# Two residual mixer blocks with streamed weights, attention and gated feed-forward

A Trainium2 kernel in raw Bass, and a series of changes to it. Each change is traced through the code, then its result is given.

The kernel runs two blocks as a sequence of weight-streaming phases listed in `PHASES`, each with a number of iterations, chunks per iteration and chunks per output group. For every chunk the sync engine loads `raw`, the scalar engine makes `w_hi` with `high`, the vector engine makes `w_lo`, with `low` for all but the first two chunks, and the tensor engine multiplies both parts into banks of `ps`. `high` and `low` run `SPLIT` = 2 chunks ahead of the multiplication, and a step table `at` places other work after them in chosen chunks. The vector engine evacuates each group and raises `banks_read`; norms go through squares on the scalar engine, `sum_squares` on the vector engine, a matmul into `bank(7)` and a square root. All order between engines comes from counted semaphores, so each engine's program order decides whether every count can be reached.

## The inputs

The reference program's inputs, by name, type and shape:

~~~text
x: float32 [1, 256, 2048]
p: float32 [1, 1, 256, 256]
ln_mix_pre: float32 [1, 2048]
w_in: float32 [1, 2048, 7168]
lb_logits: float32 [1, 1024]
hgrn_norm: float32 [1, 1024]
w_out: float32 [1, 2048, 2048]
ln_mix_post: float32 [1, 2048]
ln_ffn_pre: float32 [1, 2048]
w_up: float32 [1, 2048, 11264]
conv_w: float32 [1, 3, 11264]
conv_b: float32 [1, 11264]
w_down: float32 [1, 5632, 2048]
ln_ffn_post: float32 [1, 2048]
w_pe: float32 [1, 256, 2048]
w_pg: float32 [1, 2048, 2048]
p_2: float32 [1, 1, 256, 256]
w_in_2: float32 [1, 2048, 5120]
w_out_2: float32 [1, 2048, 2048]
attn_norm_g_2: float32 [1, 2048]
ffn_norm_g_2: float32 [1, 2048]
final_norm_g_2: float32 [2048]
lambda_q1_2: float32 [1, 128]
lambda_k1_2: float32 [1, 128]
lambda_q2_2: float32 [1, 128]
lambda_k2_2: float32 [1, 128]
subln_g_2: float32 [1, 256]
rel_bias_2: float32 [32, 4]
gmlp_ln_g_2: float32 [1, 1024]
gmlp_ln_b_2: float32 [1, 1024]
gmlp_ws_2: float32 [1, 8, 128, 128]
gmlp_b_2: float32 [1, 8, 128]
ffn_w1_2: float32 [1, 2048, 5632]
ffn_w3_2: float32 [1, 2048, 5632]
ffn_w2_2: float32 [1, 5632, 2048]
pl_w_up_2: float32 [1, 256, 2048]
pl_w_gate_2: float32 [1, 2048, 2048]
~~~

## The kernel

This version passes the check below. Parts that the changes do not touch are left out, as marked.

~~~python
from contextlib import ExitStack
import concourse.bass as bass
import numpy as np
from concourse import mybir
ALU = mybir.AluOpType
ACT = mybir.ActivationFunctionType
AX = mybir.AxisListType
F32 = mybir.dt.float32
F32R = mybir.dt.float32r
U32 = mybir.dt.uint32
P = 128
S = 256
D = 2048
KT = D // P
FF = 5632
FT = FF // P
CH = 2048
HH = 8
CHUNK = 64
EPS = 1e-6
NEG = -1e30
BUCKETS, MAX_DIST = 32, 128
LOG_SPLIT = 2.0 ** -63
LAM_INIT = 0.8 - 0.6 * float(np.exp(-0.3 * 0))
PHASES = [("in1", 7, 8, 4), ("out1", 2, 8, 4), ("up", 11, 8, 4), ("down1", 2, 22, 11),
          ("pe1", 1, 2, 1), ("pg1", 2, 8, 4), ("in2", 5, 8, 4), ("out2", 2, 8, 4),
          ("glu", 11, 8, 4), ("down2", 2, 22, 11), ("pe2", 1, 2, 1), ("pg2", 2, 8, 4)]
RAW = 4
SPLIT = 2
ROW_TILES = [[("ln_mix_pre", 16), ("ln_mix_post", 16), ("ln_ffn_pre", 16), ("ln_ffn_post", 16),
# ... lines 31 to 33 left out
def bucket_runs():
    half, exact = BUCKETS // 2, BUCKETS // 4
    rel = np.arange(-(S - 1), P)
    n = np.abs(rel)
    ratio = np.maximum(n, 1).astype(np.float32) / np.float32(exact)
    grown = np.log(ratio) / np.float32(np.log(MAX_DIST / exact)) * np.float32(half - exact)
    large = np.minimum(exact + grown.astype(np.int32), half - 1)
    bucket = np.where(rel > 0, half, 0) + np.where(n < exact, n, large)
    edges = [0] + [c for c in range(1, len(rel)) if bucket[c] != bucket[c - 1]] + [len(rel)]
    return [(int(bucket[a]), a, b) for a, b in zip(edges, edges[1:])]
# ... lines 44 to 61 left out
def two_blocks_program(nc: bass.Bass, t: dict, out: bass.AP):
    plan = stream_plan()
    ctx = ExitStack()
    with ctx:
        def sb(name, shape, dt=F32):
            return ctx.enter_context(nc.sbuf_tensor(name, shape, dt))
        sems = {}
        def sem(name):
            if name not in sems:
                sems[name] = ctx.enter_context(nc.semaphore(name))
            return sems[name]
# ... lines 73 to 76 left out
        with nc.sbuf_tensor("xa_work", [P, KT * 2 * S], F32) as xa_work:
            pass
        xa = sb("xa", [P, KT, 2 * S], F32R)
        with nc.sbuf_tensor("g_work", [P, FT * 2 * S], F32) as g_work:
# ... lines 81 to 90 left out
        with nc.sbuf_tensor("ff_out1", [P, 4, S], F32) as ff_out1:
# ... lines 92 to 97 left out
        ps = ctx.enter_context(nc.psum_tensor("ps", [P, 8, 512], F32))
        bias_dram = nc.dram_tensor("bias_rows", (4, 512), F32, kind="Internal").ap()
        col = {}
        at = 0
        for rows in ROW_TILES:
            for name, n in rows:
                col[name] = at
                at += n
        def c_of(name, first, n):
            return cols[:, col[name] + first:col[name] + first + n]
        def gw(a, n):
            return g_work[:, a:a + n]
        def xw(a, n):
            return xa_work[:, a:a + n]
        def tiles(ap):
            return ap.rearrange("p (k t) -> p k t", t=S)
        def over_tokens(c, n):
            return c.rearrange("p (k o) -> p k o", o=1).broadcast_to([P, n, S])
        def over_tiles(row, n):
            return row.rearrange("p (o t) -> p o t", o=1).broadcast_to([P, n, S])
# ... lines 118 to 148 left out
        NPH = [name for name, *_ in PHASES]
        block = ctx.enter_context(nc.Block())
        def chunk_no(ph, i, j):
            return plan[ph]["chunk"] + i * plan[ph]["body"] + j
        def iterations(eng, ph, body, peel=0, unroll=False):
            n = plan[ph]["iters"]
            if unroll or n - peel < 2:
                for i in range(n):
                    body(i)
                return
            for i in range(peel):
                body(i)
            with eng.Fori(peel, n) as i:
                body(i)
        @block.sync
        def _(sp):
            def weight(w, k0, nk, c0, n):
                return w.rearrange("(k p) n -> p k n", p=P)[:, k0:k0 + nk, bass.ds(c0, n)]
            def load(ph, i, j, src):
                pl = plan[ph]
                s = j % RAW
                c = chunk_no(ph, i, j)
                first = ph == "in1" and isinstance(i, int) and i == 0 and j < RAW
                if not first:
                    sp.wait_ge(sem("w_lo_ready"), c - pl["back"][j] + 1)
                k = src.shape[1]
                sp.dma_start(raw[s][:, :].rearrange("p (k n) -> p k n", k=k), src).then_inc(sem(f"raw_landed{s}"), 16)
            def columns(ph, mats, width, kts=KT):
                def body(i):
                    for j in range(plan[ph]["body"]):
                        if ph == "in1" and isinstance(i, int) and j < SPLIT:
                            continue
                        gr, q = divmod(j, kts // 4)
                        w = mats[gr]
                        load(ph, i, j, weight(w[0], 4 * q, 4, i * width + w[1], 512))
                iterations(sp, ph, body, peel=1 if ph == "in1" else 0)
            def embedding(ph, w):
                for j in range(2):
                    load(ph, 0, j, weight(w, 0, 2, 1024 * j, 1024))
# ... lines 188 to 207 left out
            columns("down1", [(t["w_down"][0], 0), (t["w_down"][0], 512)], 1024, kts=FT)
            sp.wait_ge(sem("up_product"), plan["up"]["iters"])
            sp.dma_start(p_in.rearrange("p (a d) -> p a d", a=2),
                         t["p"][0, 0].rearrange("(a p) d -> p a d", p=P)).then_inc(sem("p_landed"), 16)
# ... lines 212 to 222 left out
            columns("down2", [(t["ffn_w2_2"][0], 0), (t["ffn_w2_2"][0], 512)], 1024, kts=FT)
            sp.wait_ge(sem("glu_product"), plan["glu"]["iters"])
            sp.dma_start(p_in.rearrange("p (a d) -> p a d", a=2),
                         t["p_2"][0, 0].rearrange("(a p) d -> p a d", p=P)).then_inc(sem("p_landed"), 16)
# ... lines 227 to 233 left out
        Z_GROUPS = {"in1": 14, "in2": 10}
        ATT_SCALE = float(P) ** -0.5
        hf = h[:, :, :].rearrange("p k t -> p (k t)")
        g_high = g[:, FT - KT:FT, :]
        PREPS = {"in1": (hf, "ln_mix_pre", gw(12288, 4096), xa), "out1": (gw(0, 4096), None, None, xa),
# ... lines 239 to 241 left out
        FACTOR = {ph: 4 * n for n, ph in enumerate(PREPS)}
        def bank(n, k=1):
            return ps[:, n:n + k, :].rearrange("p b c -> p (b c)")
        def read(ph):
            return sem("banks_read"), plan[ph]["group"] + 4
        def h_added(ph, n):
            return sem("banks_read"), plan[ph]["group"] + n + 1
        def halves(gr):
            return ps[:, 4 * gr:4 * gr + 4, :]
        @block.gpsimd
        def _(pool):
            n_pool = [0]
            def then(ins):
                n_pool[0] += 1
                ins.then_inc(sem("pool_order"), 1)
                pool.wait_ge(sem("pool_order"), n_pool[0])
# ... lines 258 to 287 left out
            def feed_forward(ph):
                val = ff_out[1] if ph == "up" else ff_sum[1]
                prod = ff_sum[0]
                def body(i):
                    pool.wait_ge(sem(f"{ph}_gate_ready"), i + 1)
                    if ph == "up":
                        pool.wait_ge(sem("up_conv1"), i * 8 + 8)
                    else:
# ... lines 296 to 302 left out
                iterations(pool, ph, body)
            feed_forward("up")
            pool.wait_ge(sem("pg1_added"), 4)
            then(pool.memset(flip, 0.0))
# ... lines 307 to 314 left out
        def _(act):
            A = nc.scalar.activation
            def high(ph, i, j):
                pl = plan[ph]
                s = j % RAW
                if j >= pl["body"]:
                    s, i, j = j - pl["body"], i + 1, j - pl["body"]
                c = chunk_no(ph, i, j)
                act.wait_ge(sem(f"raw_landed{s}"), (i * pl["uses"][s] + (pl["used"][s] + j // RAW + 1)) * 16)
                if not (ph == "in1" and isinstance(i, int) and i == 0 and j < SPLIT):
                    act.wait_ge(sem("chunks_multiplied"), c - SPLIT + 1)
                A(w_hi[j % SPLIT][:, :], raw[s][:, :], ACT.Copy).then_inc(sem("w_hi_ready"), 1)
# ... lines 327 to 329 left out
            def square(src):
                n = squared[0]
                if n >= 2:
                    act.wait_ge(sem("squares_summed"), n - 1)
                squared[0] += 1
                A(ff_sum[n % 2][:, :, :], src, ACT.Square).then_inc(sem("squared"), 1)
            def roots(b=7):
                norms[0] += 1
                act.wait_ge(sem("token_sums"), norms[0])
                A(root[:, :], bank(b)[:, 0:S], ACT.Sqrt, bias=eps[:, 0:1], scale=1.0 / D).then_inc(sem("rooted"), 1)
            def high_part(x, q, src):
                A(x[:, 4 * q:4 * q + 4, 0:S], src, ACT.Copy).then_inc(sem("factor_high"), 1)
            def parts(ph, ready=None):
                src, gain, tmp, x = PREPS[ph]
                if ready is not None:
                    act.wait_ge(*ready)
                for q in range(4):
                    if gain:
                        scaled[0] += 1
                        act.wait_ge(sem("factor_scaled"), scaled[0])
                    high_part(x, q, tiles((tmp if gain else src)[:, q * 1024:(q + 1) * 1024]))
            def first(f):
                return lambda i: f() if isinstance(i, int) and i == 0 else None
            def stream(ph, at=None, peel=0, unroll=False):
                at = at or {}
                last = ph == NPH[-1]
                def body(i):
                    for j in range(plan[ph]["body"]):
                        if not (last and i == plan[ph]["iters"] - 1 and j + SPLIT >= plan[ph]["body"]):
                            high(ph, i, j + SPLIT)
                        if j in at:
                            at[j](i)
                iterations(act, ph, body, peel=peel, unroll=last or unroll)
            high("in1", 0, 0)
            high("in1", 0, 1)
# ... lines 365 to 375 left out
            A(lam[:, 2:4], lam[:, 0:2], ACT.Exp).then_inc(sem("lam_exp"), 1)
            stream("in1", {1: first(roots)}, peel=1)
            act.wait_ge(sem("in1_evacuated"), 14)
            A(z[:, 2048:4096], z[:, 2048:4096], ACT.Sigmoid).then_inc(sem("f_sigmoid"), 1)
# ... lines 380 to 397 left out
                row = p0[:, n, :] if n < 8 else p1[:, n - 8, :]
                A(row, row, ACT.Exp, bias=stat[:, n:n + 1]).then_inc(sem("att_exp"), 1)
            act.wait_ge(sem("att_transposed"), 1)
            A(pt_att[:, 0:1536], bank(0, 3), ACT.Copy).then_inc(sem("att_probs_copied"), 1)
            parts("out1", (sem("mixed1_ready"), 1))
            def square_outputs(ph, y, per):
                def at(gr):
                    def f(i):
                        n = 2 * i + gr
                        act.wait_ge(sem("banks_read"), plan[ph]["group"] + n + 1)
                        square(tiles(y)[:, 4 * n:4 * n + 4, :])
                    return f
                return {per - 1: at(0), 2 * per - 1: at(1)}
            stream("out1", square_outputs("out1", y1, 4), unroll=True)
            roots()
            for q in range(4):
                scaled[0] += 1
                act.wait_ge(sem("factor_scaled"), scaled[0])
                high_part(xa, q, tiles(PREPS["up"][2])[:, 4 * q:4 * q + 4, :])
            for q in range(4):
                square(tiles(hf)[:, 4 * q:4 * q + 4, :])
            def affine(ph, gr):
                def f(i):
                    act.wait_ge(sem(f"{ph}_summed{gr}"), i + 1)
                    for n in range(4):
                        c = i * 4 + (44 * gr + n)
                        A(ff_out[gr][:, n, :], ff_sum[gr][:, n, :], ACT.Identity,
                          bias=cols[:, bass.ds(c + col["conv_b"], 1)],
                          scale=cols[:, bass.ds(c + col["conv_w2"], 1)]).then_inc(sem(f"{ph}_tap{gr}"), 1)
                return f
            def gelu_gate(i):
                act.wait_ge(sem("up_conv0"), i * 8 + 8)
                A(ff_out[0][:, :, :], ff_out[0][:, :, :], ACT.Gelu_apprx_tanh).then_inc(sem("up_gate_ready"), 1)
            def silu_gate(i):
                act.wait_ge(sem("glu_summed0"), i + 1)
                A(ff_out[0][:, :, :], ff_sum[0][:, :, :], ACT.Silu).then_inc(sem("glu_gate_ready"), 1)
            def product_high(ph, i):
                act.wait_ge(sem(f"{ph}_product"), i + 1)
                A(g[:, bass.ds(i * 4, 4), 0:S] if not isinstance(i, int) else g[:, 4 * i:4 * i + 4, 0:S],
                  ff_sum[0][:, :, :], ACT.Copy).then_inc(sem(f"{ph}_high"), 1)
            def earlier_high(ph):
                def f(i):
                    if not (isinstance(i, int) and i == 0):
                        product_high(ph, i - 1)
                return f
            def both(f, f2):
                return lambda i: (f(i), f2(i))
            stream("up", {1: first(roots), 2: earlier_high("up"), 3: affine("up", 0), 5: gelu_gate, 7: affine("up", 1)}, peel=1)
            product_high("up", 10)
            stream("down1", square_outputs("down1", y2, 11), unroll=True)
            def embed(n):
                act.wait_ge(sem("p_transposed"), n)
                A(p_x[:, :, 0:S], tiles(bank(0)), ACT.Copy).then_inc(sem("p_high"), 1)
            embed(1)
            roots()
            for q in range(4):
                act.wait_ge(sem("h_ready"), q + 5)
                high_part(xa, q, tiles(hf)[:, 4 * q:4 * q + 4, :])
                if q < 2:
                    high("pe1", 0, q + SPLIT)
            def gated(ph, next_ph):
                def sigmoid(n):
                    act.wait_ge(sem("banks_read"), plan[ph]["group"] + n + 1)
                    A(ff_out[n % 2][:, :, :], ff_sum[n % 2][:, :, :], ACT.Sigmoid).then_inc(sem(f"{ph}_sigmoid"), 1)
                def after(n):
                    act.wait_ge(sem(f"{ph}_added"), n + 1)
                    square(tiles(hf)[:, 4 * n:4 * n + 4, :])
                    if next_ph:
                        scaled[0] += 1
                        act.wait_ge(sem("factor_scaled"), scaled[0])
                        high_part(PREPS[next_ph][3], n, ff_out[n % 2][:, :, :])
                at = {3: lambda i: sigmoid(2 * i), 4: lambda i: after(2 * i), 7: lambda i: sigmoid(2 * i + 1),
                      0: lambda i: after(2 * i - 1) if i else None}
                stream(ph, at, unroll=True)
                after(3)
            gated("pg1", "in2")
            stream("in2", {1: first(roots)}, peel=1)
            act.wait_ge(sem("ws_transposed"), 1)
            A(gw(11264, 1024), bank(0, 2), ACT.Copy).then_inc(sem("ws_ready"), 1)
            act.wait_ge(sem("bias_flipped"), 1)
            A(gw(10240, 1024), bank(2, 2), ACT.Copy).then_inc(sem("bias_flipped"), 1)
            act.wait_ge(sem("in2_evacuated"), 10)
            A(gw(6144, 4096), gw(6144, 4096), ACT.Gelu_apprx_tanh).then_inc(sem("ug_gelu"), 1)
            act.wait_ge(sem("v2_transposed"), 1)
            A(xw(4608, 2048), bank(4, 4), ACT.Copy).then_inc(sem("v2_tokens"), 1)
            for n in range(16):
                act.wait_ge(sem("diff_max"), n // 8 + 1)
# ... lines 485 to 500 left out
            parts("out2", (sem("mixed2_ready"), 1))
            def added(ph, next_ph, per, stats):
                def after(n):
                    if stats:
                        act.wait_ge(*h_added(ph, n))
                        square(tiles(hf)[:, 4 * n:4 * n + 4, :])
                        scaled[0] += 1
                        act.wait_ge(sem("factor_scaled"), scaled[0])
                        high_part(PREPS[next_ph][3], n, ff_out[n % 2][:, :, :])
                    else:
                        act.wait_ge(*h_added(ph, n))
                        high_part(PREPS[next_ph][3], n, tiles(hf)[:, 4 * n:4 * n + 4, :])
                stream(ph, {per - 1: lambda i: after(2 * i), 2 * per - 1: lambda i: after(2 * i + 1)}, unroll=True)
            added("out2", "glu", 4, True)
            stream("glu", {1: first(roots), 2: earlier_high("glu"), 4: silu_gate}, peel=1)
            product_high("glu", 10)
            added("down2", "pg2", 11, False)
            embed(2)
            for j in range(2):
                high("pe2", 0, j + SPLIT)
            gated("pg2", None)
            roots()
            for b in range(8):
                act.wait_ge(sem("y_transposed"), b + 1)
                A(gw(512 * b, 512), bank(b), ACT.Copy).then_inc(sem("out_rows"), 1)
        @block.tensor
        def _(pe):
            mm = nc.tensor.matmul
            norms = [0]
            def rms_sum(ph):
                norms[0] += 1
                if plan[ph]["group"]:
                    pe.wait_ge(sem("banks_read"), plan[ph]["group"])
                pe.wait_ge(sem("squares_summed"), 4 * norms[0])
                mm(bank(7)[:, 0:S], ones[:, :], part[:, :], start=True, stop=True).then_inc(sem("token_sums"), 1)
            def stream(ph, x, ready=None, norm=False):
                pl = plan[ph]
                per = pl["per"]
                name, base = ready
                def body(i):
                    for j in range(pl["body"]):
                        gr, q = divmod(j, per)
                        if norm and isinstance(i, int) and i == 0 and j == 2:
                            rms_sum(ph)
                        if norm and isinstance(i, int) and i == 0 and j == per:
                            pe.wait_ge(sem("rooted"), norms[0])
                        if q == 0 and ph == NPH[0] and isinstance(i, int):
                            pe.wait_ge(sem("h_quads"), 4)
                        elif q == 0:
                            pe.wait_ge(sem("banks_read"), pl["group"] + i * 2 + (gr - 1))
                        if gr == 0:
                            pe.wait_ge(sem(name), base + q + 1)
                        pe.wait_ge(sem("w_lo_ready"), chunk_no(ph, i, j) + 1)
                        hi = w_hi[j % SPLIT][:, :].rearrange("p (k n) -> p k n", k=4)
                        lo = w_lo[j % SPLIT][:, :].rearrange("p (k n) -> p k n", k=4)
                        for n in range(4):
                            for k in range(4):
                                w = slice(n * P, (n + 1) * P)
                                mm(ps[:, 4 * gr + n, :], hi[:, k, w], x[:, 4 * q + k, :],
                                   start=(q == 0 and k == 0), stop=False)
                                last = mm(ps[:, 4 * gr + n, 0:S], lo[:, k, w], x[:, 4 * q + k, 0:S],
                                          start=False, stop=(q == per - 1 and k == 3))
                        last.then_inc(sem("chunks_multiplied"), 1)
                iterations(pe, ph, body, peel=1 if norm else 0)
            def embedding(ph, n, norm=False):
                pe.wait_ge(sem("p_landed"), 16 * n)
                pe.wait_ge(sem("banks_read"), plan[ph]["group"] - 1)
                for k in range(2):
                    for a in range(2):
# ... lines 570 to 573 left out
                for j in range(2):
# ... lines 575 to 577 left out
                    for n8 in range(8):
                        if n8 % 4 == 0:
                            if norm and j == 0 and n8 == 4:
                                rms_sum(ph)
                                pe.wait_ge(sem("rooted"), norms[0])
                            pe.wait_ge(sem("banks_read"), plan[ph]["group"] + 2 * j + n8 // 4 - 1)
                        for k in range(2):
                            w = slice(n8 * P, (n8 + 1) * P)
# ... lines 586 to 589 left out
            pe.wait_ge(sem("rows_landed"), 16 * sum(len(r) for r in ROW_TILES))
            at = 0
            for r, rows in enumerate(ROW_TILES):
                n = sum(k for _, k in rows)
                last = nc.tensor.transpose(bank(0)[:, at:at + n], rows_in[0:n, r, :], ident[0:n, 0:n])
                at += n
            last.then_inc(sem("cols_transposed"), 1)
            pe.wait_ge(sem("x_landed"), 32)
# ... lines 598 to 604 left out
            pe.wait_ge(sem("const_ready"), 2)
            stream("in1", xa, ("factor_ready", 0), norm=True)
            pe.wait_ge(sem("in1_evacuated"), 14)
            for m, (src, b0) in enumerate([(4096, 4), (12288, 0)]):
# ... lines 609 to 642 left out
            def query_key(zq, zk, done):
                for n in range(HH):
                    last = mm(bank(0, 2)[:, n * P:(n + 1) * P], gw(zq + n * S, P), gw(zk + n * S, P), start=True, stop=True)
                last.then_inc(sem(done), 1)
                for n in range(HH):
                    last = mm(bank(2, 4)[:, n * S:(n + 1) * S], gw(zq + n * S + P, P), gw(zk + n * S, S), start=True, stop=True)
                last.then_inc(sem(done), 1)
# ... lines 650 to 662 left out
            last.then_inc(sem("att_out"), 1)
            stream("out1", xa, ("factor_ready", FACTOR["out1"]))
            rms_sum("up")
            stream("up", xa, ("factor_ready", FACTOR["up"]), norm=True)
            stream("down1", g, ("up_low", 0))
            embedding("pe1", 1, norm=True)
            stream("pg1", xa, ("factor_ready", FACTOR["pg1"]))
            stream("in2", g_high, ("factor_ready", FACTOR["in2"]), norm=True)
            pe.wait_ge(sem("ws_masked"), 1)
            pe.wait_ge(sem("in2_evacuated"), 10)
# ... lines 673 to 747 left out
        def _(dve):
            V = nc.vector
            n_order = [0]
            def then(ins):
                n_order[0] += 1
                ins.then_inc(sem("dve_order"), 1)
                dve.wait_ge(sem("dve_order"), n_order[0])
            def low(ph, i, j):
                pl = plan[ph]
                if j >= pl["body"]:
                    i, j = i + 1, j - pl["body"]
                dve.wait_ge(sem("w_hi_ready"), chunk_no(ph, i, j) + 1)
                V.tensor_tensor(w_lo[j % SPLIT][:, :], raw[j % RAW][:, :], w_hi[j % SPLIT][:, :].bitcast(F32),
                                ALU.subtract).then_inc(sem("w_lo_ready"), 1)
            norms = [0]
            highs = [0]
            summed = [0]
            def sum_squares():
                n = summed[0]
                summed[0] += 1
                dve.wait_ge(sem("squared"), n + 1)
                src = ff_sum[n % 2][:, :, :].rearrange("p k t -> p t k")
                if n % 4 == 0:
                    V.tensor_reduce(part[:, :], src, AX.X, ALU.add).then_inc(sem("squares_summed"), 1)
                else:
                    then(V.tensor_reduce(root[:, :], src, AX.X, ALU.add))
                    V.tensor_tensor(part[:, :], part[:, :], root[:, :], ALU.add).then_inc(sem("squares_summed"), 1)
                dve.wait_ge(sem("squares_summed"), n + 1)
            def reciprocal_root():
                norms[0] += 1
                dve.wait_ge(sem("rooted"), norms[0])
                V.reciprocal(scale[:, :], root[:, :]).then_inc(sem("scale_ready"), 1)
                dve.wait_ge(sem("scale_ready"), norms[0])
            def low_part(x, q, src):
                highs[0] += 1
                dve.wait_ge(sem("factor_high"), highs[0])
                V.tensor_tensor(x[:, 4 * q:4 * q + 4, S:2 * S], src, x[:, 4 * q:4 * q + 4, 0:S].bitcast(F32),
                                ALU.subtract).then_inc(sem("factor_ready"), 1)
            def apply_gain(gain, q, dst):
                V.tensor_tensor(dst, tiles(hf)[:, 4 * q:4 * q + 4, :], over_tokens(c_of(gain, 4 * q, 4), 4),
                                ALU.mult).then_inc(sem("factor_scaled"), 1)
            def parts(ph):
                src, gain, tmp, x = PREPS[ph]
                for q in range(4):
                    low_part(x, q, tiles((tmp if gain else src)[:, q * 1024:(q + 1) * 1024]))
            def first(f):
                return lambda i: f() if isinstance(i, int) and i == 0 else None
            def stream(ph, evac=None, peel=0, at=None, unroll=False):
                pl = plan[ph]
                last = ph == NPH[-1]
                per = pl["per"]
                at = at or {}
                def body(i):
                    for j in range(pl["body"]):
                        if not (last and i == pl["iters"] - 1 and j + SPLIT >= pl["body"]):
                            low(ph, i, j + SPLIT)
                        if j in at:
                            at[j](i)
                        if evac and j % per == per - 1:
                            dve.wait_ge(sem("chunks_multiplied"), chunk_no(ph, i, j) + 1)
                            evac(i, j // per)
                iterations(dve, ph, body, peel=peel, unroll=last or unroll)
            def sum_halves(gr, dst):
                return V.tensor_reduce(dst, halves(gr).rearrange("p b (a t) -> p b t a", a=2), AX.X, ALU.add)
            def slab(ap, i, gr):
                if isinstance(i, int):
                    return tiles(ap[:, (2 * i + gr) * 1024:(2 * i + gr + 1) * 1024])
                return tiles(ap[:, bass.ds(i * 2048 + gr * 1024, 1024)])
            def scaled_tiles(q):
                return tiles(hf[:, q * 1024:(q + 1) * 1024])
# ... lines 818 to 839 left out
            for q in range(4):
                sum_squares()
            dve.wait_ge(sem("lb_exp"), 1)
            then(V.reciprocal(lb[:, 16:24], lb[:, 8:16]))
# ... lines 844 to 853 left out
            def evac_scaled(ph):
                def f(i, gr):
                    dst = slab(z if ph == "in1" else gw(0, 10240), i, gr)
                    n = i * 2 + (plan[ph]["group"] + gr + 1)
                    sum_halves(gr, dst).then_inc(sem("banks_read"), 1)
                    dve.wait_ge(sem("banks_read"), n)
                    V.tensor_tensor(dst, dst, over_tiles(scale[:, :], 4), ALU.mult).then_inc(sem(f"{ph}_evacuated"), 1)
                return f
            stream("in1", evac_scaled("in1"), peel=1, at={2: first(reciprocal_root)})
            zf = z[:, 2048:4096]
            dve.wait_ge(sem("in1_evacuated"), 14)
# ... lines 865 to 867 left out
            then(last)
            V.tensor_scalar(e_ring[0], zf, LOG_SPLIT, None, ALU.max).then_inc(sem("f_split"), 1)
            V.tensor_scalar(e_ring[1], zf, 1.0 / LOG_SPLIT, 1.0, ALU.mult, ALU.min).then_inc(sem("f_split"), 1)
            then(V.tensor_scalar(hg_k, zf, -1.0, 1.0, ALU.mult, ALU.add))
# ... lines 872 to 879 left out
            def pair(l):
                m = P if l == 0 else 64 >> (l - 1)
                def view(ap):
                    v = ap.rearrange("p (n u m) -> p n u m", u=2, m=m)
                    return v[:, :, 0, :], v[:, :, 1, :]
                return view, m
            def relative(l):
# ... lines 887 to 892 left out
                if m == P:
                    four = lambda ap: ap.rearrange("p (n c t) -> p n c t", c=4, t=CHUNK)
                    bq, dq = four(zf), four(e_ring[l % 2])
                    end = lambda c: bq[:, :, c, CHUNK - 1:CHUNK].broadcast_to([P, HH, CHUNK])
                    V.tensor_tensor(dq[:, :, 0, :], end(0), bq[:, :, 0, :], ALU.subtract)
                    V.tensor_tensor(dq[:, :, 1, :], end(1), bq[:, :, 1, :], ALU.subtract)
# ... lines 899 to 906 left out
            def factors(l):
                view, m = pair(l)
                x1, x2 = view(x_ring[l % 2])
                e1, e2 = view(e_ring[l % 2])
                k1, _ = view(hg_k)
                _, q2 = view(z[:, 0:2048])
                V.tensor_tensor(x1, e1, k1, ALU.mult)
                return V.tensor_tensor(x2, e2, q2, ALU.mult)
            def merge(l):
                dve.wait_ge(sem("level_done"), l + 1)
                if l == 0:
                    return V.tensor_copy(cross, bank(0, 2).rearrange("p (n t) -> p n t", t=P))
                dve.wait_ge(sem("level_merged"), l)
                mask = level_mask[:, l - 1, :].bitcast(U32).rearrange("p (o t) -> p o t", o=1).broadcast_to([P, 16, P])
                return V.copy_predicated(scores, mask, bank(4 * (l % 2), 4).rearrange("p (n t) -> p n t", t=P))
# ... lines 922 to 940 left out
            def softmax_rows(rows0, rows1, tag, counts):
                for n, rows in enumerate((rows0, rows1)):
                    V.tensor_reduce(stat[:, 8 * n:8 * n + 8], rows, AX.X, ALU.max, negate=True).then_inc(sem(f"{tag}_max"), 1)
                for n, rows in enumerate((rows0, rows1)):
                    dve.wait_ge(sem(f"{tag}_exp"), 8 * n + 8)
                    if counts is not None:
                        w = P if n == 0 else S
                        then(V.tensor_tensor(rows, rows, counts[:, S - w:S].rearrange("p (o k) -> p o k", o=1)
# ... lines 949 to 951 left out
            def normalize(rows0, rows1):
                for n, rows in enumerate((rows0, rows1)):
                    w = P if n == 0 else S
                    last = V.tensor_tensor(rows, rows, stat[:, 32 + 8 * n:40 + 8 * n].rearrange("p (n o) -> p n o", o=1)
                                           .broadcast_to([P, 8, w]), ALU.mult)
                return last
            then(V.tensor_scalar(union, count, 1.0, -1.0, ALU.min, ALU.add))
            then(V.tensor_scalar(union, union, -NEG, None, ALU.mult))
            for n, rows in enumerate((p0, p1)):
                dve.wait_ge(sem("att_scores"), n + 1)
# ... lines 962 to 972 left out
            dve.wait_ge(sem("mixed1_ready"), 1)
            parts("out1")
            def evac_plain(dst):
                def f(i, gr):
                    sum_halves(gr, slab(dst, i, gr)).then_inc(sem("banks_read"), 1)
                return f
            def add_normed(q, y, gain):
                yq = tiles(y)[:, 4 * q:4 * q + 4, :]
                then(V.tensor_tensor(yq, yq, over_tiles(scale[:, :], 4), ALU.mult))
                for k in range(4 * q, 4 * q + 4):
                    last = V.scalar_tensor_tensor(h[:, k, :], tiles(y)[:, k, :], c_of(gain, k, 1), h[:, k, :], ALU.mult, ALU.add)
                last.then_inc(sem("h_ready"), 1)
            def evac_squared(ph, y, per):
                at = {0: lambda i: sum_squares() if i else None, per: lambda i: sum_squares()}
                stream(ph, evac_plain(y), at=at, unroll=True)
                sum_squares()
                reciprocal_root()
            evac_squared("out1", y1, 4)
            tmp = tiles(PREPS["up"][2])
            for q in range(4):
                add_normed(q, y1, "ln_mix_post")
                dve.wait_ge(sem("h_ready"), q + 1)
                apply_gain("ln_ffn_pre", q, tmp[:, 4 * q:4 * q + 4, :])
                if q:
                    low_part(xa, q - 1, tmp[:, 4 * q - 4:4 * q, :])
            low_part(xa, 3, tmp[:, 12:16, :])
            for q in range(4):
                sum_squares()
            def summed_up(ph, i, gr):
                if gr == 0 and not (isinstance(i, int) and i == 0):
                    dve.wait_ge(sem(f"{ph}_low"), i)
                sum_halves(gr, ff_sum[gr][:, :, :]).then_inc(sem("banks_read"), 1)
                dve.wait_ge(sem("banks_read"), i * 2 + (plan[ph]["group"] + gr + 1))
                V.tensor_tensor(ff_sum[gr][:, :, :], ff_sum[gr][:, :, :], over_tiles(scale[:, :], 4), ALU.mult)\
                    .then_inc(sem(f"{ph}_summed{gr}"), 1)
            def convolve(i, gr):
                dve.wait_ge(sem(f"up_summed{gr}"), i + 1)
                for tap in (1, 2):
                    for n in range(4):
                        if tap == 1:
                            dve.wait_ge(sem(f"up_tap{gr}"), i * 4 + (n + 1))
                        else:
                            dve.wait_ge(sem(f"up_conv{gr}"), i * 8 + (n + 1))
                        c = i * 4 + (44 * gr + n + col[f"conv_w{2 - tap}"])
                        V.scalar_tensor_tensor(ff_out[gr][:, n, tap:S], ff_sum[gr][:, n, 0:S - tap], cols[:, bass.ds(c, 1)],
                                               ff_out[gr][:, n, tap:S], ALU.mult, ALU.add).then_inc(sem(f"up_conv{gr}"), 1)
            def earlier_value(i):
                if not (isinstance(i, int) and i == 0):
                    convolve(i - 1, 1)
            stream("up", lambda i, gr: summed_up("up", i, gr), peel=1,
                   at={0: earlier_value, 2: first(reciprocal_root), 4: lambda i: convolve(i, 0)})
            convolve(plan["up"]["iters"] - 1, 1)
            evac_squared_down = {0: lambda i: sum_squares() if i else None, 11: lambda i: sum_squares()}
            stream("down1", evac_plain(y2), at=evac_squared_down, unroll=True)
            sum_squares()
            def embed_parts(n):
                dve.wait_ge(sem("p_high"), n)
                V.tensor_tensor(p_x[:, :, S:2 * S], tiles(bank(0)), p_x[:, :, 0:S].bitcast(F32), ALU.subtract)\
                    .then_inc(sem("p_ready"), 1)
            def embed_group(ph, n):
                dve.wait_ge(sem("chunks_multiplied"), chunk_no(ph, 0, n // 2) + 1)
                sum_halves(n % 2, tiles(pe_out)[:, 4 * n:4 * n + 4, :]).then_inc(sem("banks_read"), 1)
            embed_parts(1)
            reciprocal_root()
            for q in range(4):
                add_normed(q, y2, "ln_ffn_post")
                low_part(xa, q, tiles(hf)[:, 4 * q:4 * q + 4, :])
                if q == 0:
# ... lines 1041 to 1043 left out
                    low("pe1", 0, q + SPLIT)
            embed_group("pe1", 2)
            embed_group("pe1", 3)
            def gated(ph, next_ph):
                def gate(n):
                    dve.wait_ge(sem(f"{ph}_sigmoid"), n + 1)
                    then(V.tensor_tensor(ff_out[n % 2][:, :, :], ff_out[n % 2][:, :, :], tiles(pe_out)[:, 4 * n:4 * n + 4, :], ALU.mult))
                    hq = tiles(hf)[:, 4 * n:4 * n + 4, :]
                    V.tensor_tensor(hq, hq, ff_out[n % 2][:, :, :], ALU.add).then_inc(sem(f"{ph}_added"), 1)
                    if next_ph:
                        dve.wait_ge(sem(f"{ph}_added"), n + 1)
                        apply_gain(PREPS[next_ph][1], n, ff_out[n % 2][:, :, :])
                def after(n):
                    sum_squares()
                    if next_ph:
                        low_part(PREPS[next_ph][3], n, ff_out[n % 2][:, :, :])
                def evac(i, gr):
                    sum_halves(gr, ff_sum[gr][:, :, :]).then_inc(sem("banks_read"), 1)
                at = {0: lambda i: gate(2 * i - 1) if i else None, 1: lambda i: after(2 * i - 1) if i else None,
                      4: lambda i: gate(2 * i), 5: lambda i: after(2 * i)}
                dve.wait_ge(*read("pe" + ph[-1]))
                stream(ph, evac, at=at, unroll=True)
                gate(3)
                after(3)
            gated("pg1", "in2")
            dve.wait_ge(sem("lam_exp"), 1)
            then(V.tensor_tensor(lam[:, 4:5], lam[:, 3:4], lam[:, 2:3], ALU.subtract))
            then(V.tensor_scalar(lam[:, 5:6], lam[:, 4:5], -LAM_INIT, None, ALU.add))
            stream("in2", evac_scaled("in2"), peel=1, at={2: first(reciprocal_root)})
            dve.wait_ge(sem("in2_evacuated"), 10)
            dve.wait_ge(sem("bias_masked"), 1)
            for n, rows in enumerate((d0, d1)):
                dve.wait_ge(sem("diff_scores"), n + 1)
                w = P if n == 0 else S
                src = (bank(0, 2) if n == 0 else bank(2, 4)).rearrange("p (h m k) -> p h m k", m=2, k=w)
                for m in range(2):
# ... lines 1080 to 1082 left out
            dve.wait_ge(sem("diff_masked"), 2)
            softmax_rows(d0, d1, "diff", None)
            r = stat[:, 32:48].rearrange("p (a m) -> p a m", m=2)[:, :, 1]
            then(V.tensor_scalar(r, r, lam[:, 5:6], None, ALU.mult))
            then(normalize(d0, d1))
            for rows in (d0, d1):
# ... lines 1089 to 1093 left out
            dve.wait_ge(sem("vg_sums"), 1)
            then(V.tensor_scalar(root[:, :], bank(3)[:, 0:S], 1.0 / 1024, None, ALU.mult))
            V.tensor_tensor(tiles(vg), tiles(vg), over_tiles(root[:, :], 8), ALU.subtract).then_inc(sem("vg_centered"), 1)
            dve.wait_ge(sem("vg_centered"), 1)
# ... lines 1098 to 1104 left out
            then(V.reciprocal(xw(6656, 1024), xw(6656, 1024)))
            four = lambda ap: ap.rearrange("p (h m t) -> p h m t", m=2, t=S)
            od = four(gw(0, 2048))
            for m in range(2):
# ... lines 1109 to 1117 left out
            def added(ph, next_ph, per, gain):
                def evac(i, gr):
                    n = 2 * i + gr
                    dst = tiles(hf)[:, 4 * n:4 * n + 4, :]
                    then(V.tensor_tensor(dst, dst, halves(gr)[:, :, 0:S], ALU.add))
                    V.tensor_tensor(dst, dst, halves(gr)[:, :, S:2 * S], ALU.add).then_inc(sem("banks_read"), 1)
                    dve.wait_ge(*h_added(ph, n))
                    if gain:
                        apply_gain(gain, n, ff_out[n % 2][:, :, :])
                def after(n):
                    if gain:
                        sum_squares()
                    low_part(PREPS[next_ph][3], n, ff_out[n % 2][:, :, :] if gain else tiles(hf)[:, 4 * n:4 * n + 4, :])
                stream(ph, evac, at={0: lambda i: after(2 * i - 1) if i else None, per: lambda i: after(2 * i)}, unroll=True)
                after(3)
            added("out2", "glu", 4, "ffn_norm_g_2")
            stream("glu", lambda i, gr: summed_up("glu", i, gr), peel=1, at={2: first(reciprocal_root)})
            added("down2", "pg2", 11, None)
            embed_parts(2)
            for j in range(2):
                low("pe2", 0, j + SPLIT)
                embed_group("pe2", 2 * j)
                embed_group("pe2", 2 * j + 1)
            gated("pg2", None)
            reciprocal_root()
            y = gw(14336, 4096)
# ... lines 1144 to 1147 left out
_INS = ["x", "p", "ln_mix_pre", "w_in", "lb_logits", "hgrn_norm", "w_out", "ln_mix_post", "ln_ffn_pre", "w_up", "conv_w",
# ... lines 1149 to 1152 left out
def kernel(**inputs):
# ... lines 1154 to 1159 left out
    for name in _INS:
        a = _np.ascontiguousarray(inputs[name])
        arrays[f"in_{name}_dram"] = a
        args[name] = nc.dram_tensor(f"in_{name}_dram", a.shape, _mybir.dt.from_np(a.dtype), kind="ExternalInput").ap()
    out = nc.dram_tensor("out_0_dram", (1, S, D), _mybir.dt.float32, kind="ExternalOutput").ap()
# ... lines 1165 to 1168 left out
~~~

## The check

Each version is built for the chip and then run in the instruction-level simulator with its race detector on. The run must end, and the outputs must be finite and agree with the reference within bounds. A version can fail by a data race (a PSUM bank conflict among them), a semaphore race, a deadlock, NaN or inf, wrong values, a read of memory that it has not written, or a refusal by the build. The simulator fills memory that was never written with NaN and refuses most reads of bytes that still belong to an earlier tile.

## Change 1, to the kernel above

~~~diff
--- before.py
+++ after.py
@@ -407,14 +407,17 @@
                         act.wait_ge(sem("banks_read"), plan[ph]["group"] + n + 1)
                         square(tiles(y)[:, 4 * n:4 * n + 4, :])
                     return f
-                return {per - 1: at(0), 2 * per - 1: at(1)}
-            stream("out1", square_outputs("out1", y1, 4), unroll=True)
+                return {per: at(0), 0: lambda i: at(1)(i - 1) if i else None}, at(1)
+            def squared_stream(ph, y, per):
+                steps, final = square_outputs(ph, y, per)
+                stream(ph, steps, unroll=True)
+                final(plan[ph]["iters"] - 1)
+            squared_stream("out1", y1, 4)
             roots()
             for q in range(4):
                 scaled[0] += 1
                 act.wait_ge(sem("factor_scaled"), scaled[0])
                 high_part(xa, q, tiles(PREPS["up"][2])[:, 4 * q:4 * q + 4, :])
-            for q in range(4):
                 square(tiles(hf)[:, 4 * q:4 * q + 4, :])
             def affine(ph, gr):
                 def f(i):
~~~

On the scalar engine, the change moves the `out1` squares one chunk later through a new `squared_stream`, has `square_outputs` return a pair, and merges the following squares of `hf` into the `high_part` loop. Two things are to be checked: whether every remaining caller of `square_outputs` uses the pair as `stream` expects, and whether each merged `square` gets its `squares_summed` count without waiting on a later `high_part`.

`PHASES` gives `out1` two iterations of eight chunks, and `squared_stream` unpacks the pair for it. The line `stream("down1", square_outputs("down1", y2, 11), unroll=True)` is untouched and passes the tuple itself. There `if j in at:` compares an integer with a dictionary and a function, never matches, and all four `down1` squares vanish. That fault lies after the merged loop in the scalar engine's program, so the loop is met first.

Eight sums come before the merged loop: four ahead of `in1` and four in `evac_squared("out1", y1, 4)`. The merged squares are therefore numbers 8 to 11, and number n waits for `squares_summed` of n - 1. Numbers 8 and 9 pass on 7 and 8. Number 10, at q = 2, needs 9.

The vector engine's ninth sum stands behind `low_part(xa, 3, tmp[:, 12:16, :])`, which waits for this phase's fourth `factor_high`. Three have been given; the fourth, `high_part` at q = 3, stands behind square 10. The square waits for the sum, the sum for the low part, and the low part for a copy behind the square.

Verdict: it deadlocks.

Result: the version deadlocked.

~~~text
DeadlockException: Deadlock detected!
simulate(): machine quiescent with 14 timeline(s) still parked — deadlock:
  Core 0: DVE waits for ACT, ACT waits for DVE.
  The program has branches, so an instruction said to be still to come may never run.
  Core 0: DVE is stuck at I-8741 (TensorTensor, kernel.py:787): factor_high (Sem144) is 11 and must be >= 12. ACT I-1480 (Activation, kernel.py:341) would add 1, but comes 1 instruction after I-1478, where ACT is stuck; 20 more instructions would add to it.
  Core 0: ACT is stuck at I-1478 (Activation, kernel.py:335): squares_summed (Sem146) is 8 and must be >= 9. DVE I-8743 (TensorReduce, kernel.py:774) would add 1, but comes 1 instruction after I-8741, where DVE is stuck; 19 more instructions would add to it.
  Core 0: SP is stuck at I-9898 (FusedRegOps, just before kernel.py:
~~~

## Change 2, to the kernel above

~~~diff
--- before.py
+++ after.py
@@ -1022,8 +1022,8 @@
             stream("up", lambda i, gr: summed_up("up", i, gr), peel=1,
                    at={0: earlier_value, 2: first(reciprocal_root), 4: lambda i: convolve(i, 0)})
             convolve(plan["up"]["iters"] - 1, 1)
-            evac_squared_down = {0: lambda i: sum_squares() if i else None, 11: lambda i: sum_squares()}
-            stream("down1", evac_plain(y2), at=evac_squared_down, unroll=True)
+            squares_later = {1: lambda i: sum_squares() if i else None, 12: lambda i: sum_squares()}
+            stream("down1", evac_plain(y2), at=squares_later, unroll=True)
             sum_squares()
             def embed_parts(n):
                 dve.wait_ge(sem("p_high"), n)
~~~

The change moves the vector engine's two in-stream `sum_squares` calls in `down1` from chunks 0 and 11 to chunks 1 and 12. Two things are to be checked: whether the extra `low` before each call gets its `w_hi_ready` count without the scalar engine's `square` waiting on that call's `squares_summed`, and whether four sums still reach `part` in order before `reciprocal_root`.

`down1` has two iterations of 22 chunks, and twelve sums precede it: four for `in1`, four for `out1`, four ahead of `up`. Its squares are numbers 12 to 15, issued at chunks 10 and 21 of each iteration, and they wait for `squares_summed` of 11, 12, 13 and 14. At chunk 12 of iteration 0 `low` needs `high` for chunk 14, which follows square 12; that square needs 11, already counted. At chunk 1 of iteration 1 `low` needs `high` for chunk 3, behind square 13, which needs 12. Square 14 needs 13, raised at chunk 12 of iteration 0, and square 15 needs 14, raised at chunk 1. No square waits for a sum that stands behind it.

`sum_squares` takes n = 12 at chunk 12, 13 at chunk 1, 14 at chunk 12 and 15 after the stream. Number 12 is a multiple of four and rewrites `part`; the others add to it, each waiting for its own count. The fourth `rms_sum`, in `pe1`, waits for 16 before reading `part`, and `reciprocal_root` waits for the `rooted` that follows.

Verdict: it passes the check.

Result: the version passed the check.

## Change 3, to the kernel above

~~~diff
--- before.py
+++ after.py
@@ -466,9 +466,10 @@
                         scaled[0] += 1
                         act.wait_ge(sem("factor_scaled"), scaled[0])
                         high_part(PREPS[next_ph][3], n, ff_out[n % 2][:, :, :])
-                at = {3: lambda i: sigmoid(2 * i), 4: lambda i: after(2 * i), 7: lambda i: sigmoid(2 * i + 1),
-                      0: lambda i: after(2 * i - 1) if i else None}
+                at = {4: lambda i: sigmoid(2 * i), 5: lambda i: after(2 * i),
+                      0: lambda i: sigmoid(2 * i - 1) if i else None, 1: lambda i: after(2 * i - 1) if i else None}
                 stream(ph, at, unroll=True)
+                sigmoid(3)
                 after(3)
             gated("pg1", "in2")
             stream("in2", {1: first(roots)}, peel=1)
~~~

The change moves the scalar engine's `sigmoid` and `after` steps in `gated` one chunk later, with the odd groups carried into the next iteration and `sigmoid(3)` placed after the stream. Two things are to be checked: whether each `sigmoid` precedes, in both engines' order, the `gate` that waits for it, and whether `ff_sum[n % 2]` keeps its group until that `sigmoid` has read it.

Each gated phase has two iterations of eight chunks. The vector engine evacuates at chunks 3 and 7, and gates at chunk 4 and at chunk 0 of the next iteration, after `low` for chunks 6 and 2. The scalar engine now issues `sigmoid` in those same chunks, after `high` for chunks 6 and 2. `sigmoid(n)` waits only for `banks_read` of group + n + 1, raised one chunk earlier, so `gate(n)` gets its count of n + 1. The scalar `after(n)` comes one chunk later and waits for the `added` that this `gate` raises. `sigmoid(3)` needs the evacuation at the last chunk 7, and `gate(3)` follows the stream.

`ff_sum[1]` receives group 1 at chunk 7 of iteration 0. The printed calls put 16 squares before `pg1` and 24 before `pg2`, so `after(n)` squares into `ff_sum[n % 2]`, and only once `added` shows that `gate(n)` saw the sigmoid. The next evacuation into that buffer, two groups later, stands behind `gate(n)` and its `sum_squares` in the vector program. Each group is read before it is replaced.

Verdict: it passes the check.

Result: the version passed the check.

## Change 4, on top of change 3

~~~diff
--- before.py
+++ after.py
@@ -407,8 +407,12 @@
                         act.wait_ge(sem("banks_read"), plan[ph]["group"] + n + 1)
                         square(tiles(y)[:, 4 * n:4 * n + 4, :])
                     return f
-                return {per - 1: at(0), 2 * per - 1: at(1)}
-            stream("out1", square_outputs("out1", y1, 4), unroll=True)
+                return {per: at(0), 0: lambda i: at(1)(i - 1) if i else None}, at(1)
+            def squared_stream(ph, y, per):
+                steps, final = square_outputs(ph, y, per)
+                stream(ph, steps, unroll=True)
+                final(plan[ph]["iters"] - 1)
+            squared_stream("out1", y1, 4)
             roots()
             for q in range(4):
                 scaled[0] += 1
@@ -440,11 +444,13 @@
                     if not (isinstance(i, int) and i == 0):
                         product_high(ph, i - 1)
                 return f
-            def both(f, f2):
-                return lambda i: (f(i), f2(i))
-            stream("up", {1: first(roots), 2: earlier_high("up"), 3: affine("up", 0), 5: gelu_gate, 7: affine("up", 1)}, peel=1)
+            def earlier_affine(i):
+                if not (isinstance(i, int) and i == 0):
+                    affine("up", 1)(i - 1)
+            stream("up", {0: earlier_affine, 1: first(roots), 2: earlier_high("up"), 4: affine("up", 0), 5: gelu_gate}, peel=1)
+            affine("up", 1)(plan["up"]["iters"] - 1)
             product_high("up", 10)
-            stream("down1", square_outputs("down1", y2, 11), unroll=True)
+            squared_stream("down1", y2, 11)
             def embed(n):
                 act.wait_ge(sem("p_transposed"), n)
                 A(p_x[:, :, 0:S], tiles(bank(0)), ACT.Copy).then_inc(sem("p_high"), 1)
@@ -511,7 +517,8 @@
                     else:
                         act.wait_ge(*h_added(ph, n))
                         high_part(PREPS[next_ph][3], n, tiles(hf)[:, 4 * n:4 * n + 4, :])
-                stream(ph, {per - 1: lambda i: after(2 * i), 2 * per - 1: lambda i: after(2 * i + 1)}, unroll=True)
+                stream(ph, {per: lambda i: after(2 * i), 0: lambda i: after(2 * i - 1) if i else None}, unroll=True)
+                after(3)
             added("out2", "glu", 4, True)
             stream("glu", {1: first(roots), 2: earlier_high("glu"), 4: silu_gate}, peel=1)
             product_high("glu", 10)
@@ -984,7 +991,7 @@
                     last = V.scalar_tensor_tensor(h[:, k, :], tiles(y)[:, k, :], c_of(gain, k, 1), h[:, k, :], ALU.mult, ALU.add)
                 last.then_inc(sem("h_ready"), 1)
             def evac_squared(ph, y, per):
-                at = {0: lambda i: sum_squares() if i else None, per: lambda i: sum_squares()}
+                at = {1: lambda i: sum_squares() if i else None, per + 1: lambda i: sum_squares()}
                 stream(ph, evac_plain(y), at=at, unroll=True)
                 sum_squares()
                 reciprocal_root()
@@ -1023,8 +1030,8 @@
             stream("up", lambda i, gr: summed_up("up", i, gr), peel=1,
                    at={0: earlier_value, 2: first(reciprocal_root), 4: lambda i: convolve(i, 0)})
             convolve(plan["up"]["iters"] - 1, 1)
-            evac_squared_down = {0: lambda i: sum_squares() if i else None, 11: lambda i: sum_squares()}
-            stream("down1", evac_plain(y2), at=evac_squared_down, unroll=True)
+            squares_later = {1: lambda i: sum_squares() if i else None, 12: lambda i: sum_squares()}
+            stream("down1", evac_plain(y2), at=squares_later, unroll=True)
             sum_squares()
             def embed_parts(n):
                 dve.wait_ge(sem("p_high"), n)
@@ -1054,18 +1061,19 @@
                     if next_ph:
                         dve.wait_ge(sem(f"{ph}_added"), n + 1)
                         apply_gain(PREPS[next_ph][1], n, ff_out[n % 2][:, :, :])
-                def after(n):
-                    sum_squares()
+                def low_after(n):
                     if next_ph:
                         low_part(PREPS[next_ph][3], n, ff_out[n % 2][:, :, :])
                 def evac(i, gr):
                     sum_halves(gr, ff_sum[gr][:, :, :]).then_inc(sem("banks_read"), 1)
-                at = {0: lambda i: gate(2 * i - 1) if i else None, 1: lambda i: after(2 * i - 1) if i else None,
-                      4: lambda i: gate(2 * i), 5: lambda i: after(2 * i)}
+                at = {0: lambda i: gate(2 * i - 1) if i else None, 1: lambda i: sum_squares() if i else None,
+                      2: lambda i: low_after(2 * i - 1) if i else None,
+                      4: lambda i: gate(2 * i), 5: lambda i: sum_squares(), 6: lambda i: low_after(2 * i)}
                 dve.wait_ge(*read("pe" + ph[-1]))
                 stream(ph, evac, at=at, unroll=True)
                 gate(3)
-                after(3)
+                sum_squares()
+                low_after(3)
             gated("pg1", "in2")
             dve.wait_ge(sem("lam_exp"), 1)
             then(V.tensor_tensor(lam[:, 4:5], lam[:, 3:4], lam[:, 2:3], ALU.subtract))
@@ -1129,7 +1137,7 @@
                     if gain:
                         sum_squares()
                     low_part(PREPS[next_ph][3], n, ff_out[n % 2][:, :, :] if gain else tiles(hf)[:, 4 * n:4 * n + 4, :])
-                stream(ph, evac, at={0: lambda i: after(2 * i - 1) if i else None, per: lambda i: after(2 * i)}, unroll=True)
+                stream(ph, evac, at={1: lambda i: after(2 * i - 1) if i else None, per + 1: lambda i: after(2 * i)}, unroll=True)
                 after(3)
             added("out2", "glu", 4, "ffn_norm_g_2")
             stream("glu", lambda i, gr: summed_up("glu", i, gr), peel=1, at={2: first(reciprocal_root)})
~~~

The change moves the scalar engine's remaining square, affine and `high_part` steps one chunk later, with matching vector-engine shifts of `sum_squares` and `low_part`. Two things are to be checked: whether `affine("up", 1)(i - 1)` overwrites `ff_out[1]` only after the previous product has read it, and whether the waits on `squared`, `squares_summed`, `factor_scaled` and `factor_high` form no cycle with `high` and `low`.

Write k for i - 1: the affine for k runs at chunk 0 of iteration k + 1, and the reader it must follow is product k - 1. At chunk 2 of iteration k, `earlier_high("up")` has waited for `up_product` of k, which counts products 0 to k - 1. The closing affine, k = 10, follows iteration 10's wait for 10. `earlier_value` waits for `up_tap1` in the same chunk 0, and `ff_sum[1]` is refilled only at chunk 7, behind it.

Chunk j begins with `high` or `low` for chunk j + 2. `out1` squares sit at scalar chunks 4 and 0, the sums at vector chunks 5 and 1; `down1` has 11 and 0 against 12 and 1. Squares 4 to 7 need 3, 4, 5 and 6 sums; the fifth and sixth come at chunk 5 of iteration 0 and chunk 1 of iteration 1, ahead of squares 6 and 7.

In `gated`, `gate` at chunk 4 raises `factor_scaled`, `after` at 5 raises `factor_high`, and `low_after` waits at 6. In `added` those steps are `per - 1`, `per` and `per + 1`. Each of these waits points to a step of an earlier chunk or to a scalar step of the same chunk.

Verdict: it passes the check.

Result: the version passed the check.

## Change 5, on top of change 2

~~~diff
--- before.py
+++ after.py
@@ -407,8 +407,12 @@
                         act.wait_ge(sem("banks_read"), plan[ph]["group"] + n + 1)
                         square(tiles(y)[:, 4 * n:4 * n + 4, :])
                     return f
-                return {per - 1: at(0), 2 * per - 1: at(1)}
-            stream("out1", square_outputs("out1", y1, 4), unroll=True)
+                return {per: at(0), 0: lambda i: at(1)(i - 1) if i else None}, at(1)
+            def squared_stream(ph, y, per):
+                steps, final = square_outputs(ph, y, per)
+                stream(ph, steps, unroll=True)
+                final(plan[ph]["iters"] - 1)
+            squared_stream("out1", y1, 4)
             roots()
             for q in range(4):
                 scaled[0] += 1
~~~

The change has `square_outputs` return a pair and runs the scalar engine's `out1` squares one chunk later through a new `squared_stream`, which issues the last square after the stream. Two things are to be checked: whether the vector engine's `sum_squares` in `evac_squared("out1", y1, 4)` can wait for these squares without a cycle, and whether the `down1` stream still receives a step table that issues its squares.

In `out1` the scalar squares now stand at chunk 4, at chunk 0 of iteration 1, at chunk 4, and in `final`, each behind the `high` for two chunks on. The vector sums stand in the same chunks behind the matching `low`. Squares 4 to 7 wait for 3, 4, 5 and 6 sums; the fifth and sixth come at chunk 4 of iteration 0 and chunk 0 of iteration 1. This place holds.

`stream("down1", square_outputs("down1", y2, 11), unroll=True)` still takes the return value whole, now a tuple. `at = at or {}` keeps it, and `if j in at:` finds no integer in a dictionary and a function, so no `down1` square is issued.

Twelve sums precede `down1`. At chunk 12 of iteration 0 the vector engine, having done `low` through chunk 14, waits for `squared` of 13. The tensor engine finishes chunk 14 and waits for `w_lo_ready` of chunk 15, behind that sum. The scalar engine's `high` for chunk 17 waits for chunk 15's multiplication. Its next square is in `gated("pg1", "in2")`, behind that `high`, so the circle is closed.

Verdict: it deadlocks.

Result: the version deadlocked.

~~~text
DeadlockException: Deadlock detected!
simulate(): machine quiescent with 43 timeline(s) still parked — deadlock:
  core 0 I-1168: parked on SemWait { wait: SyncWait { sync_type: semaphore, id: 129, ant_name: Some("pg1_added"), wait_mode: sem_ge_imm, wait_value: Some(4), wait_reg: None }, receive_overhead_ns: 35 }
  core 0 I-1172: parked on DeviceAcquire { device: Engine { engine: Pool, component: WAIT_STAGE }, role: OTHER, parts: DeviceParts { mask: 65535, mode: 0 } }
  core 0 I-1763: parked on SemWait { wait: SyncWait { sync_type: semaphore, id: 113, ant_name: Some("chunks_multiplied"), wait_mode: sem_ge_imm, wait_value: Some(176), wait_reg: None }, receive_overhead_ns: 8 }
  core 0 I-1765: parked on DeviceAcquire { device: Engine { engine: Activation, component: WAIT_STAGE }, role: OTHER, parts: DeviceParts { mask: 65535, mode: 0 } }
[cut]
~~~
